# A change to a kernel

A Trainium2 kernel in raw Bass. Each change is traced through the code before it is run; then its result is given, and at the end why.

## The inputs

From the reference program:

~~~python
D_MODEL = 1024
BATCH = 1
SEQ = 256
DEPTH = 2
N_META = 16
GRID_W = 64
BLOCK = 128
FRONT_PAD = BLOCK - N_META
EPS = 1e-6
D_FF = 4 * D_MODEL
A_HEADS = 4
A_DK = 128
A_DV = 128
A_CHUNK = 64
A_CONV = 5
A_QKW = A_HEADS * A_DK
A_VW = A_HEADS * A_DV
B_HEADS = 8
B_KV = 2
B_HD = 64
B_WIN = 128
B_QW = B_HEADS * B_HD
B_KVW = B_KV * B_HD
C_HEADS = 8
C_KV = 2
C_HD = 128
C_QW = C_HEADS * C_HD
C_KVW = C_KV * C_HD
ROPE_THETA = 10000.0
MIX_AB = A_VW + B_QW
AB_SIZES = (A_QKW, A_QKW, A_VW, A_VW, 2 * A_HEADS, 2 * A_HEADS, B_QW, B_KVW, B_KVW)
IN_AB = sum(AB_SIZES)
IN_C = C_QW + 2 * C_KVW
N_MEM = 256
NEG_INF = -1e30
HEAD_DIM = 64
ROPE_DIM = HEAD_DIM // 4
ROPE_THETA_2 = 500000.0
A_HEADS_2 = 8
A_WIDTH = A_HEADS_2 * HEAD_DIM
MOBA_BLOCK = 256
MOBA_TOPK = 3
MOBA_QCHUNK = 32
B_GROUPS = 8
B_WIDTH = B_GROUPS * HEAD_DIM
GMLP_CHUNK = 128
GLA_HEADS = 4
GLA_DK = (D_MODEL // 2) // GLA_HEADS
GLA_DV = D_MODEL // GLA_HEADS
GLA_LOWRANK = 16
GLA_TAU = 16.0
GLA_CHUNK = 64
def setup_inputs(seed=0):
    out = dict(first_inputs(seed))
    for name, value in second_inputs(seed + 1).items():
        if name != "x":
            out[name + "_2"] = value
    return out
def setup_inputs(seed=0):
    import zlib
    import numpy as np
    out = dict(_drawn_inputs(seed))
    spreads = {}
    factors = {'attn_norm_g': 3.498,
     'a_out_norm_g': 5.881,
     'b_q_norm_g': 8.0,
     'b_k_norm_g': 8.0,
     'b_sink': 8.0,
     'c_q_norm_g': 8.0,
     'c_k_norm_g': 8.0,
     'norm_mix_2': 3.08,
     'norm_mem_q_2': 8.0,
     'norm_mem_kv_2': 8.0,
     'norm_ffn_2': 3.991,
     'ev_q_gain_2': 8.0,
     'ev_k_gain_2': 8.0,
     'ev_b_s_2': 8.0,
     'ev_ln_g_2': 8.0,
     'ev_ln_b_2': 8.0,
     'od_b_g_2': 8.0,
     'od_o_gain_2': 7.978,
     'xa_q_gain_2': 8.0,
     'xa_k_gain_2': 8.0}
    for name, (base, spread) in spreads.items():
        noise = np.random.default_rng([zlib.crc32(name.encode()), seed]).standard_normal(out[name].shape)
        drawn = base * np.exp(spread * noise) if base else spread * noise
        out[name] = jnp.asarray(drawn.astype(out[name].dtype))
    for name, factor in factors.items():
        out[name] = (out[name] * factor).astype(out[name].dtype)
    return out
~~~

## The kernel

This version passes the check below. Parts that the changes do not touch are left out, as marked.

~~~python
from contextlib import ExitStack
import numpy as np
import concourse.bass as bass
from concourse import mybir
F32, F32R, I32 = mybir.dt.float32, mybir.dt.float32r, mybir.dt.int32
ALU, ACT, AX = mybir.AluOpType, mybir.ActivationFunctionType, mybir.AxisListType
P = 128
D = 1024
KD = D // P
NMETA, SEQ, GRID_W = 16, 256, 64
T = NMETA + SEQ
REAL = slice(NMETA, T)
TILES = [(0, NMETA), (NMETA, NMETA + P), (NMETA + P, T)]
WINDOW = 128
BLOCK = 512
# ... lines 16 to 37 left out
    for base in (0, 64):
# ... lines 39 to 62 left out
    early = {}
# ... lines 64 to 73 left out
        at, place = 0, {}
# ... lines 75 to 80 left out
    def __init__(self, first, blocks, up=None, down=None, token_blocks=(), done=None):
        self.first, self.blocks, self.n, self.up, self.down = first, blocks, len(blocks), up, down
        self.token_blocks, self.done = token_blocks, done
def weight_plan(w):
    phases, at = {}, 0
# ... lines 86 to 89 left out
        phases[name] = Phase(at, blocks, **more)
# ... lines 91 to 129 left out
    for layer in range(2):
# ... lines 131 to 133 left out
LATE_ROWS = {"conv": 0, "a_out": 60, "b_q": 61, "b_k": 62, "c_q": 63, "c_k": 64, "ev_q": 65, "ev_k": 66,
             "xa_q": 67, "xa_k": 71, "od_o": 75, "od_b": 83}
# ... lines 136 to 140 left out
def program(nc, w, out):
    phases, n_blocks = weight_plan(w)
    (_, C), (_, E) = shape_constants()
    (cw, ew) = (sum(n for _, n in C.values()), sum(n for _, n in E.values()))
    with ExitStack() as ctx:
# ... lines 146 to 154 left out
        a_hi, a_lo = sb("a_hi", [P, KD, T], F32R), sb("a_lo", [P, KD, T], F32R)
        cst = sb("cst", [P, cw])
        early = sb("early", [P, KD * SEQ])
# ... lines 158 to 167 left out
        psum = [ctx.enter_context(nc.psum_tensor(f"ps{i}", [P, 512], F32)) for i in range(8)]
        tile_bank, b4, b5, b6, b7 = psum[:4], psum[4], psum[5], psum[6], psum[7]
# ... lines 170 to 192 left out
        hn_sq, hn_r, hn_n, hn_t = area(work, 0, 2, 512), area(work, 1024, 2, T), area(work, 1568, 2, T), area(work, 2112, 2, T)
# ... lines 194 to 196 left out
        gain_rows, late_rows = area(mx, 3 * D, P), area(mx, 3 * D + P, P)
# ... lines 198 to 216 left out
        a_log, dt_bias, sink = area(small, 256, 8), area(small, 264, 8), area(small, 272, 8)
# ... lines 218 to 229 left out
        wg1, wg2 = area(small, 300, KD, 16), area(mx, 13312, BLOCK)
# ... lines 231 to 234 left out
        x_in, ident_in, cst_in, gains_in, rows_in, misc_in, late_in, mem_in, ws_in, wg_in = (
            sem(n) for n in "x_in ident_in cst_in gains_in rows_in misc_in late_in mem_in ws_in wg_in".split())
# ... lines 237 to 240 left out
        operand_high, operand_split = sem("operand_high"), sem("operand_split")
# ... lines 242 to 245 left out
        hn_squared, hn_summed, hn_ln, hn_rs, hn_scaled = (
            sem(n) for n in "hn_squared hn_summed hn_ln hn_rs hn_scaled".split())
        hn_swapped, hn_roped, hn_gated = sem("hn_swapped"), sem("hn_roped"), sem("hn_gated")
        at_scored, at_biased, at_max, at_exp, at_prob = (
            sem(n) for n in "at_scored at_biased at_max at_exp at_prob".split())
        at_turned, at_copied, at_summed = sem("at_turned"), sem("at_copied"), sem("at_summed")
# ... lines 252 to 276 left out
        def quarter(part, b, q):
            return part[:, q].rearrange("p (k n) -> p k n", n=(2 if wide[b] else 1) * P)
        def attention_out(operand, x):
# ... lines 280 to 286 stand in the diff
            return 4 + 3 * i // 2, 4 + 3 * (i + 1) // 2
        def window_units():
# ... lines 289 to 293 left out
        DELTA_BANKS = ((b4, b5, b6, b7), tuple(tile_bank))
# ... lines 295 to 318 left out
        def first_of(name):
            return phases[name].first
        block = ctx.enter_context(nc.Block())
        @block.sync
        def _(sp):
            sp.dma_start(x_rows, w["x"][0].rearrange("(m p) d -> p m d", p=P)).then_inc(x_in, 16)
            for i, name in enumerate(("attn_norm_g", "mlp_norm_g", "norm_mix_2", "norm_mem_q_2", "norm_mem_kv_2", "norm_ffn_2")):
                sp.dma_start(gain_rows[16 * i:16 * i + 16], w[name].rearrange("l (k p) -> (l k) p", p=P))\
# ... lines 327 to 332 stand in the diff
                for into, width, source in loads:
                    chunks = source.shape[1]
                    slot = raw[:, b % 2]
                    if wide[b]:
                        target = slot.rearrange("p (k two) n -> p k (two n)", two=2)[:, 0:chunks]
                    else:
                        target = slot[:, 0:chunks, into:into + width]
                    sp.dma_start(target, source).then_inc(raw_in[b % 2], 16)
            for name, ph in phases.items():
# ... lines 342 to 349 left out
                        load(ph.first + i, ph.blocks[i])
                else:
                    for i, loads in enumerate(ph.blocks):
# ... lines 353 to 358 stand in the diff
            def split_ready(b, q, g=None):
                pe.wait_ge(low_split, looped(4 * b + q + 1, 4 * LOOP_BLOCKS, g))
            def transposed_tile(q, x, ts, bank, ready=None):
# ... lines 362 to 368 stand in the diff
                return mm
            def token_tile(q, n_quarters, n, x, ts, bank, at):
                for k in range(KD):
                    for i, (ux, wx) in enumerate(((0, w_hi), (0, w_lo), (1, w_hi))):
                        mm = pe.matmul(bank[:, at:at + n_quarters * n].rearrange("p (q n) -> p q n", n=n), x[ux][:, k, ts],
                                       wx[:, q:q + n_quarters, k * P:k * P + n],
                                       start=k == 0 and i == 0, stop=k == KD - 1 and i == 2)
# ... lines 376 to 379 left out
            def block_t(b, x, ts, ready=None, norm=None, then=None, g=None):
                for t in range(4):
                    if t == 2 and norm is not None:
                        norm_sum(norm)
                        if then is not None:
                            then()
                    tile_t(b, t, x, ts, ready if t == 0 else None, g)
            def tile_t(b, t, x, ts, ready=None, g=None):
                split_ready(b, t, g)
                bank_free(b, t, g)
                transposed_tile(t, x, ts, tile_bank[t], ready).then_inc(tile_summed, 1)
            def block_wide(b, unit, chunks, ts, ready, g=None):
                n = ts.stop - ts.start
                for t in range(8):
# ... lines 394 to 398 left out
                    for k in range(chunks):
                        if t == 0:
                            pe.wait_ge(operand_split, looped(ready + k + 1, 4 * LOOP_UNITS, g))
# ... lines 402 to 410 left out
            def tile_v(b, t, x, offset):
# ... lines 412 to 415 left out
                token_tile(t // 2 * 2, 2, P, x, slice(at_, at_ + P), tile_bank[t], 0).then_inc(tile_summed, 1)
# ... lines 417 to 434 left out
            ropes = [0]
            def hn_sum(u_, tiles, n, matrix):
                pe.wait_ge(hn_squared, u_ + 1)
# ... lines 438 to 443 left out
            def hn_swap(u_, r, n, swap):
                pe.wait_ge(hn_scaled, u_ + 1)
# ... lines 446 to 449 left out
            def head_norms(units, swap=None, between=None):
                base, r0 = hn[0], ropes[0]
                for i, (tiles, n, matrix) in enumerate(units):
                    hn_sum(base + i, tiles, n, matrix)
                    if swap is not None and i >= 1:
                        hn_swap(base + i - 1, r0 + i - 1, units[i - 1][1], swap)
                    if between is not None:
                        between(i)
                if swap is not None:
                    hn_swap(base + len(units) - 1, r0 + len(units) - 1, units[-1][1], swap)
                    ropes[0] += len(units)
                hn[0] += len(units)
            at = [0]
            def attention(units, following):
                base, split0, n = at[0], op[0], len(units)
# ... lines 465 to 472 left out
                def turn(i):
# ... lines 474 to 477 left out
                    for c, (rows, first, _) in enumerate(x["keys"]):
                        mm = pe.transpose((b6, b7)[v % 2][0:rows, c * P:c * P + x["nq"]],
                                          at_p[0:x["nq"], v % 3, first:first + rows], ident[0:x["nq"], 0:x["nq"]])
                    mm.then_inc(at_turned, 1)
                def values(i):
                    x, v = units[i], base + i
                    pe.wait_ge(at_copied, v + 1)
                    if i >= 3:
                        pe.wait_ge(operand_split, split0 + i - 2)
# ... lines 487 to 493 stand in the diff
                pe.wait_ge(tile_read, tile_at[first_of(following)])
                for k in range(n + 5):
# ... lines 496 to 498 left out
                        turn(k - 3)
                    if k >= 5:
# ... lines 501 to 512 stand in the diff
                    block_t(first + 1, u, ts, g=g)
                    block_wide(first + 2, 0, 4, ts, base, g)
                    block_t(first + 3, u, ts, g=g)
                    block_wide(first + 4, 1, 4, ts, base + 4, g)
                last = first + phases[name].n - 3
                block_t(last, u, ts)
                for i in (N_UNITS - 2, N_UNITS - 1):
# ... lines 520 to 526 stand in the diff
                    b += 1
                    if i % 2 == 0 and i >= 2:
                        block_wide(b, i // 2 - 1, 4, ts, base + 2 * i - 4)
# ... lines 530 to 538 stand in the diff
                    if i >= 2:
                        pe.wait_ge(M["d_copied"], i - 1)
                    if i == 0:
                        pe.wait_ge(hn_scaled, hn[0])
                    for h in range(A_HEADS):
                        mm = pe.transpose((b4, b5)[i % 2][0:e - s, h * P:(h + 1) * P],
                                          qkv[:, source + h, s:e], ident)
# ... lines 546 to 555 left out
                for c, (s, e) in enumerate(TILES):
# ... lines 557 to 559 left out
                    for d in range(2):
                        rows, kk, kq, _ = DELTA_BANKS[d]
# ... lines 562 to 653 left out
            def linear_attention(memory_tiles):
# ... lines 655 to 683 left out
                for c in range(4):
                    half, cs = slice(64 * (c % 2), 64 * (c % 2) + 64), slice(64 * c, 64 * c + 64)
# ... lines 686 to 689 left out
                    for h in range(4):
                        for r in range(2):
                            vs = slice((2 * h + r) * P, (2 * h + r + 1) * P)
# ... lines 693 to 722 left out
            for k in range(KD):
                ks = slice(k * P, (k + 1) * P)
                turn_rows(tile_bank, [(0, NMETA, meta_rows[0:NMETA, ks])]
                          + [(NMETA + m * P, P, x_rows[:, m, ks]) for m in range(2)])
            pe.wait_ge(turn_read, n_turn[0])
            def turn_late_rows():
                pe.wait_ge(rows_in, 16 * N_ROW_LOADS)
# ... lines 730 to 736 stand in the diff
            b = first_of("ab_kvb")
            for t in range(3):
                split_ready(b, t if t < 2 else 3)
                bank_free(b, t)
                transposed_tile(t, u, full, tile_bank[t]).then_inc(tile_summed, 1 if t < 2 else 2)
            pe.wait_ge(tile_read, tile_at[b + 1])
            for m, (s, e) in enumerate(TILES):
# ... lines 744 to 747 left out
            pe.wait_ge(hn_scaled, hn[0])
# ... lines 749 to 751 left out
            for m, h in window_units():
                lo, hi = TILES[m]
                half = slice(64 * (h % 2), 64 * (h % 2) + 64)
                g = h // 4
                units.append(dict(
# ... lines 757 to 770 stand in the diff
                    norm_turn(rs, [0, 16, 144])
            pe.wait_ge(mem_in, 16)
            for k in range(KD):
                turn_rows((b4, b5), [(m * P, P, mem_rows[:, m, k * P:k * P + P]) for m in range(2)])
            b = first_of("c_kv")
            for t in range(2):
                split_ready(b, t)
                bank_free(b, t)
                transposed_tile(t, u, slice(0, T), tile_bank[t]).then_inc(tile_summed, 1)
# ... lines 780 to 785 left out
            token_tile(2, 2, P, u, slice(0, P), tile_bank[3], 0).then_inc(tile_summed, 1)
# ... lines 787 to 791 left out
            pe.wait_ge(hn_roped, ropes[0])
            pe.wait_ge(tile_read, tile_at[b + 1])
            units = []
            for m in range(2):
                for h in range(8):
                    g = h // 4
                    units.append(dict(
# ... lines 799 to 808 stand in the diff
                    block_t(b, u, REAL, ready=ready, norm=REAL)
                    norm_turn(rs, [16, 144])
                    block_t(b + 1, u, REAL)
                    block_v(b + 2, u, NMETA)
                    block_t(b + 3, u, REAL)
# ... lines 814 to 823 left out
                pe.wait_ge(operand_split, op[0])
# ... lines 825 to 831 left out
                if layer == 0:
                    memory_tiles(0, 4)
                    head_norms([(1, SEQ, blk64)] * 8, table("swap_halves"), between=lambda i: memory_tiles(*ev_fill(i)))
                    pe.wait_ge(hn_roped, ropes[0])
                    units = []
                    for m in range(2):
                        for h in range(8):
                            half = slice(64 * (h % 2), 64 * (h % 2) + 64)
                            units.append(dict(
                                q=[mq[half, h // 2, m * P:m * P + P]], k=[mk[half, h // 2, 0:(m + 1) * P]], nq=P,
# ... lines 842 to 856 stand in the diff
                units = []
                for m in range(2):
                    for h in range(4):
                        units.append(dict(
                            q=[xq[:, 2 * h + c, m * P:m * P + P] for c in range(2)],
                            k=[xk[:, 2 * h + c] for c in range(2)], nq=P, nk=SEQ, parts=slice(0, P),
# ... lines 863 to 869 stand in the diff
        def _(act):
            op, fin, step = [0], [0], [0]
            def link(ins):
                step[0] += 1
                ins.then_inc(act_step, 1)
                act.wait_ge(act_step, step[0])
            def split_high(b, q, g=None):
# ... lines 877 to 882 left out
                act.activation(quarter(w_hi, b, q), raw_quarter(b, q), ACT.Copy).then_inc(high_split, 1)
# ... lines 884 to 891 left out
            def finish_chunk(k, norm, ready, ts, source=None):
# ... lines 893 to 895 left out
                act.wait_ge(*ready)
                act.activation(u_hi[:, k, ts], x, ACT.Copy, scale=gain(norm, k)).then_inc(operand_high, 1)
# ... lines 898 to 902 left out
            def norm_rs(target, n, scale=1.0 / D):
                norms[0] += 1
                act.wait_ge(norm_summed, norms[0])
                act.activation(target, b7[:, 0:n], ACT.Ln, bias=eps, scale=scale).then_inc(norm_ln, 1)
# ... lines 907 to 913 stand in the diff
                    v = base + i
                    act.wait_ge(*wait)
                    if v >= 2:
                        act.wait_ge(hn_summed, v - 1)
                    act.activation(hn_sq[:, v % 2, 0:columns], source, ACT.Square).then_inc(hn_squared, 1)
                def scale(i):
# ... lines 920 to 926 stand in the diff
                    act.wait_ge(hn_ln, v + 1)
                    act.activation(hn_r[:, v % 2, 0:tokens], hn_r[:, v % 2, 0:tokens], ACT.Exp, scale=-0.5)\
                        .then_inc(hn_rs, 1)
                square(0)
                for i in range(n):
                    if i + 1 < n:
                        square(i + 1)
                    scale(i)
                    if between is not None:
                        between(i)
                hn[0] += n
            at = [0]
            def attention(units):
                base, n = at[0], len(units)
# ... lines 941 to 953 left out
                def copy(i):
# ... lines 955 to 958 left out
                    rows = x["rows"]
                    c = 0
                    while c < len(rows):
# ... lines 962 to 964 left out
                        ins = act.activation(at_pt[0:rows[c], v % 2, c:e, 0:x["nq"]],
# ... lines 966 to 968 left out
                    ins.then_inc(at_copied, 1)
                def result(i):
                    x, v = units[i], base + i
                    act.wait_ge(at_summed, v + 1)
                    act.activation(attention_out(a_hi, x), attention_bank(x, v), ACT.Copy).then_inc(operand_high, 1)
# ... lines 974 to 987 left out
            def mlp_relu(name, norm, ts):
                first, base, f0 = phases[name].first, op[0], ff[0]
                def up(b, unit, g=None):
                    for t in range(4):
                        act.wait_ge(ff_ready, looped(f0 + 4 * unit + t + 1, 4 * LOOP_UNITS, g))
                        act.activation(a_hi[:, 4 * (unit % 2) + t, ts], ff_a[:, t % 2, ts], ACT.Copy).then_inc(operand_high, 1)
# ... lines 994 to 1061 left out
            act.wait_ge(hn_scaled, hn[0])
            for g in range(2):
                for half in range(2):
                    ins = act.activation(kdup[64 * half:64 * half + 64, g], kb[64 * g:64 * g + 64], ACT.Copy)
            ins.then_inc(M["kv_dup"], 1)
            act.wait_ge(misc_in, 16 * N_MISC_LOADS)
            attention([dict(nq=TILES[m][1] - TILES[m][0], nk=T, kind="window", head=h, rows=[16, P, P],
                            parts=slice(64 * (h % 2), 64 * (h % 2) + 64), chunks=slice(4 + h // 2, 5 + h // 2),
# ... lines 1070 to 1078 left out
            for i, (m, source) in enumerate(delta_turns()):
                n = TILES[m][1] - TILES[m][0]
                act.wait_ge(M["d_turned"], i + 1)
                act.activation((v_tok if source == 8 else k_tok)[0:n, m], (b4, b5)[i % 2][0:n, 0:4 * P].rearrange(
                    "p (h d) -> p h d", h=4), ACT.Copy).then_inc(M["d_copied"], 1)
# ... lines 1084 to 1086 left out
            for c, (s, e) in enumerate(TILES):
# ... lines 1088 to 1094 left out
                for level in range(1, n_levels(n)):
                    for d in range(2):
                        act.wait_ge(M["d_w"], step_at(c, level, d) + 1)
                        act.activation(wt[d][0:n, 0:4 * n], DELTA_BANKS[d][3][0:n, 0:4 * n], ACT.Copy)\
                            .then_inc(M["d_w_copied"], 1)
            act.wait_ge(tile_read, tile_at[phases["ab_qkvz"].first] + 16)
# ... lines 1101 to 1113 stand in the diff
            norm_rs(rs, T)
            mlp_relu("mlp0", "attn1", slice(0, T))
            norm_rs(rs, T)
            stream("c_q", nothing)
            for k in range(KD):
# ... lines 1119 to 1125 left out
            b = tile_at[phases["c_q"].first]
# ... lines 1127 to 1133 left out
            for layer in range(2):
                def memory_operand():
                    for k in range(KD):
                        act.activation(a_hi[:, k, 0:SEQ], memory[:, k], ACT.Copy, scale=gain(f"memkv{layer}", k))\
                            .then_inc(operand_high, 1)
# ... lines 1139 to 1143 left out
                if layer == 0:
# ... lines 1145 to 1161 left out
                    head_norms([(x[:, i], SEQ, 1.0 / 64, SEQ, (tile_read, first + 4 * j + i + 1))
                                for j, x in enumerate((mq, mk)) for i in range(4)],
                               between=lambda i: memory_tiles(*ev_fill(i)))
                    attention([dict(nq=P, nk=(m + 1) * P, kind="causal", rows=[P] * (m + 1),
                                    parts=slice(64 * (h % 2), 64 * (h % 2) + 64), chunks=slice(h // 2, h // 2 + 1),
# ... lines 1167 to 1172 left out
                    act.activation(g_var, g_var, ACT.Exp, scale=-0.5).then_inc(M["g_ln"], 1)
                    for c in range(2):
                        act.wait_ge(M["g_read"], c + 1)
                        act.activation(a_hi[:, 4:8, 16 + c * P:16 + (c + 1) * P], g_out(c), ACT.Copy)\
                            .then_inc(operand_high, 1)
# ... lines 1178 to 1227 left out
        def _(dve):
# ... lines 1229 to 1247 left out
            def low_part(target, source, high):
                op[0] += 1
                dve.wait_ge(operand_high, op[0])
                dve.tensor_tensor(target, source, high.bitcast(F32), ALU.subtract).then_inc(operand_split, 1)
            def finish_low(k, norm, ts, source=None):
                op[0] += 1
                dve.wait_ge(operand_high, op[0])
                dve.scalar_tensor_tensor(u_lo[:, k, ts], hidden[:, k, ts], gain(norm, k),
                                         u_hi[:, k, ts].bitcast(F32), ALU.mult, ALU.subtract).then_inc(operand_split, 1)
# ... lines 1257 to 1260 left out
            def turn_rs(target, n):
                turns[0] += 1
                dve.wait_ge(rs_turned, turns[0])
                dve.tensor_copy(target, b6[:, 0:n * P].rearrange("p (m c) -> p m c", c=P)[:, :, 0]).then_inc(rs_tok_ready, 1)
# ... lines 1265 to 1270 left out
            def scaled_tokens(target, t, gt, column):
                dve.wait_ge(tile_summed, gt + 1)
                dve.tensor_scalar(target, tile_bank[t][:, 0:HALF], column, None, ALU.mult).then_inc(tile_read, 1)
# ... lines 1274 to 1278 left out
            hn, ropes, gated = [0], [0], [0]
            def head_norms(units, rope=None, gate=None, ts=slice(0, T), between=None):
                base, r0, n = hn[0], ropes[0], len(units)
                chunk = [0]
                def scale(i):
                    sources, gains_, targets = units[i]
                    v = base + i
                    dve.wait_ge(hn_rs, v + 1)
                    if rope is not None and r0 + i >= 2:
                        dve.wait_ge(hn_swapped, r0 + i - 1)
                    for source, g, target in zip(sources, gains_, targets):
                        w_ = source.shape[1]
                        if rope is not None:
                            target = hn_n[:, (r0 + i) % 2, 0:w_]
                        ins = dve.scalar_tensor_tensor(target, source, g, hn_r[:, v % 2, 0:w_], ALU.mult, ALU.mult)
                    ins.then_inc(hn_scaled, 1)
                def rotate(i):
                    r, target = r0 + i, units[i][2][0]
                    w_ = target.shape[1]
                    cos, sin = rope[i]
                    dve.wait_ge(hn_scaled, base + i + 1)
                    dve.tensor_tensor(target, hn_n[:, r % 2, 0:w_], cos, ALU.mult)
# ... lines 1301 to 1333 stand in the diff
                base, n = at[0], len(units)
                def maximum(i):
                    x, v = units[i], base + i
                    q, s, nk = slice(0, x["nq"]), v % 2, x["nk"]
                    dve.wait_ge(at_scored, v + 1)
                    logits = (b4, b5)[s][q, 0:nk]
                    if x["kind"]:
                        if v >= 2:
                            dve.wait_ge(at_exp, v - 1)
                        if x["kind"] == "window":
                            ins = dve.scalar_tensor_tensor(at_s[q, s, 0:nk], x["bias"][q], x["slope"], logits,
                                                           ALU.mult, ALU.add)
                        else:
                            ins = dve.tensor_tensor(at_s[q, s, 0:nk], logits, x["bias"], ALU.add)
# ... lines 1348 to 1384 left out
            def mlp_relu(name, norm, ts):
                first, base, f0 = phases[name].first, op[0], ff[0]
                def low(unit, t, g):
                    k = 4 * (unit % 2) + t
                    dve.wait_ge(operand_high, looped(base + 4 * unit + t + 1, 4 * LOOP_UNITS, g))
                    dve.tensor_tensor(a_lo[:, k, ts], ff_a[:, t % 2, ts], a_hi[:, k, ts].bitcast(F32), ALU.subtract)\
                        .then_inc(operand_split, 1)
# ... lines 1392 to 1465 left out
            dve.tensor_scalar(col("b_q"), col("b_q"), 64.0 ** -0.5, None, ALU.mult)
            dve.tensor_scalar(col("c_q"), col("c_q"), 128.0 ** -0.5, None, ALU.mult)
            dve.tensor_scalar(col("ev_q"), col("ev_q"), 64.0 ** -0.5, None, ALU.mult)
            dve.tensor_scalar(late[:, LATE_ROWS["xa_q"]:LATE_ROWS["xa_q"] + 4],
                              late[:, LATE_ROWS["xa_q"]:LATE_ROWS["xa_q"] + 4], 256.0 ** -0.5, None,
                              ALU.mult).then_inc(turn_read, 1)
# ... lines 1472 to 1480 left out
                dve.wait_ge(tile_read, tile_at[phases["ab_qkvz"].first] + c + 1)
                link(dve.tensor_scalar(qkv[:, c], xa[:, c, 0:T], col("conv", c), None, ALU.mult))
                for j in range(1, 5):
                    ins = dve.scalar_tensor_tensor(qkv[:, c], xa[:, c, j:j + T], col("conv", 12 * j + c), qkv[:, c],
                                                   ALU.mult, ALU.add)
# ... lines 1486 to 1666 left out
            for layer in range(2):
# ... lines 1668 to 1748 left out
                else:
# ... lines 1750 to 1768 left out
                        dve.tensor_scalar(la[:, h], (b5, b6)[h % 2][:, 0:SEQ], col("od_b", h), None, ALU.add)\
# ... lines 1770 to 1779 left out
                    ins.then_inc(M["l_scan"], 1)
# ... lines 1781 to 1797 left out
                    for c in range(4):
# ... lines 1799 to 1801 left out
                        if c < 3:
                            dve.wait_ge(M["l_ds"], c + 1)
                            for half in range(2):
                                new = (b4, b5)[half][:].rearrange("p (h v) -> p h v", h=2)
                                part = l_state[:, 2 * half:2 * half + 2]
                                if c == 0:
                                    ins = dve.tensor_copy(part, new)
                                else:
# ... lines 1810 to 1813 left out
                                    ins = dve.tensor_tensor(part, part, new, ALU.add)
                            ins.then_inc(M["l_dsr"], 1)
# ... lines 1816 to 1818 left out
                    head_norms([([lo_t[:, 2 * h + r] for r in range(2)], [col("od_o", 2 * h + r) for r in range(2)],
                                 [lo_t[:, 2 * h + r] for r in range(2)]) for h in range(4)],
                               gate=[lr[:, c] for c in range(8)], ts=REAL)
# ... lines 1822 to 1830 left out
                for x, g, between in ((xk, "xa_k", second_xq), (xq, "xa_q", None)):
                    head_norms([([x[:, 2 * h + r] for r in range(2)], [col(g, 2 * layer + r) for r in range(2)],
                                 [x[:, 2 * h + r] for r in range(2)]) for h in range(4)], between=between)
                attention([dict(nq=P, nk=SEQ, kind=None, parts=slice(0, P), chunks=slice(2 * h, 2 * h + 2),
                                tokens=slice(16 + m * P, 16 + (m + 1) * P)) for m in range(2) for h in range(4)])
                residual(f"x_out{layer}", f"ffn{layer}", REAL)
                rms_ready()
                mlp_swiglu(f"swiglu{layer}", "mix1" if layer == 0 else None, REAL)
            closing(2 + 2 * KD)
# ... lines 1840 to 1865 stand in the diff
                    pool.wait_ge(norm_summed, n)
                for k in range(KD):
                    f = fin[0]
# ... lines 1869 to 1871 left out
                        pool.tensor_copy(square_sum[:, ts], squares[:, f % 2, ts]).then_inc(sum_added, 1)
                    else:
                        pool.wait_ge(sum_added, f)
# ... lines 1875 to 1880 stand in the diff
                    mask = early_table(f"level{level}")[0:n, 0:n].unsqueeze(1).to_broadcast([n, 4, n])
                    for d in range(2):
                        if level == 0:
# ... lines 1884 to 1896 left out
            def later(target, source):
                pool.dma_start(target, source).then_inc(late_in, 16)
# ... lines 1899 to 1905 left out
            pool.wait_ge(turn_read, 2 + 2 * KD)
# ... lines 1907 to 1913 left out
            pool.wait_ge(turn_read, 2 + 2 * KD + 4)
# ... lines 1915 to 1926 left out
    (tables, _), (early, _) = shape_constants()
# ... lines 1928 to 1934 left out
~~~

## The check

Each version is built for the chip and then run in the instruction-level simulator with its race detector on. The run must end, and the outputs must be finite and agree with the reference within bounds. A version can fail by a data race, a semaphore race, a deadlock, NaN or inf, wrong values, a read of memory that it has not written, or a refusal by the build. The simulator fills memory that was never written with NaN and refuses most reads of bytes that still belong to an earlier tile. The race detector takes semaphore waits and drains, with what follows from them, as order. Queue order serves between TensorE's matmuls and transposes, except in the row-tile case below; on another engine it does not order a compute instruction's write after an earlier compute instruction's read, whatever the distance. It also counts as data races, when nothing orders them, two engines on one PSUM bank and 32-partition quadrant, reads included; two matmuls from different row tiles of one tiling mode into one bank and quadrant; and two Pool instructions in which different Q7 cores both read or both write the same 16 partitions, the cores being counted from each operand's start partition. A wait on an engine's compute instruction covers its earlier compute instructions. Most reads of SBUF or PSUM bytes last written under another tensor's name are refused, padding included.

## Change 1, to the kernel above

~~~diff
--- before.py
+++ after.py
@@ -280,7 +280,7 @@
             return operand[x["parts"], x["chunks"], x["tokens"]]
         def attention_bank(x, v):
             n = x["chunks"].stop - x["chunks"].start
-            return tile_bank[v % 3][x["parts"], 0:n * P].rearrange("p (c q) -> p c q", q=P)[:, :, 0:x["nq"]]
+            return tile_bank[1 + v % 3][x["parts"], 0:n * P].rearrange("p (c q) -> p c q", q=P)[:, :, 0:x["nq"]]
         def g_out(c):
             return gt[:, c].rearrange("p (g i) -> p g i", g=4)
         def ev_fill(i):
@@ -327,6 +327,20 @@
                     .then_inc(gains_in, 16)
             sp.dma_start(meta_rows[0:NMETA], w["meta_tokens"]).then_inc(x_in, 16)
             sp.dma_start(ident, w["shape_tables"][:, 0:P]).then_inc(ident_in, 16)
+            def rows(target, at, n, source):
+                sp.dma_start(target[at:at + n], source).then_inc(rows_in, 16)
+            def late_parameters():
+                R = LATE_ROWS
+                rows(late_rows, R["conv"], 60, w["conv_w_a"].rearrange("o j (t p) -> (o j t) p", p=P))
+                for name, key in (("a_out", "a_out_norm_g"), ("c_q", "c_q_norm_g"), ("c_k", "c_k_norm_g")):
+                    rows(late_rows, R[name], 1, w[key])
+                for name, key in (("b_q", "b_q_norm_g"), ("b_k", "b_k_norm_g"), ("ev_q", "ev_q_gain_2"), ("ev_k", "ev_k_gain_2")):
+                    for half in range(2):
+                        rows(late_rows[:, 64 * half:64 * half + 64], R[name], 1, w[key])
+                for name, key in (("xa_q", "xa_q_gain_2"), ("xa_k", "xa_k_gain_2")):
+                    rows(late_rows, R[name], 4, w[key].rearrange("l (r p) -> (l r) p", p=P))
+                rows(late_rows, R["od_o"], 8, w["od_o_gain_2"].rearrange("o h (r p) -> (o h r) p", p=P))
+                rows(late_rows, R["od_b"], 4, w["od_b_g_2"].rearrange("o (r p) -> (o r) p", p=P))
             def load(b, loads, g=None):
                 if b >= 2:
                     sp.wait_ge(low_split, looped(4 * (b - 1), 4 * LOOP_BLOCKS, g))
@@ -353,6 +367,7 @@
                         load(ph.first + i, loads)
                         if ph.first + i == 0:
                             sp.dma_start(cst[:, P:cw], w["shape_tables"][:, P:cw]).then_inc(cst_in, 16)
+                            late_parameters()
         @block.tensor
         def _(pe):
             op = [0]
@@ -362,7 +377,7 @@
                 n = ts.stop - ts.start
                 for k in range(KD):
                     if ready is not None:
-                        pe.wait_ge(operand_split, ready + k + 1)
+                        pe.wait_ge(operand_split, ready[k])
                     for i, (wx, ux) in enumerate(((w_hi, 0), (w_hi, 1), (w_lo, 0))):
                         mm = pe.matmul(bank[:, 0:n], wx[:, q, k * P:(k + 1) * P], x[ux][:, k, ts],
                                        start=k == 0 and i == 0, stop=k == KD - 1 and i == 2)
@@ -487,7 +502,7 @@
                     nv = len(x["keys"][0][2])
                     for r in range(nv):
                         for c, (rows, _, vs) in enumerate(x["keys"]):
-                            mm = pe.matmul(tile_bank[v % 3][x["parts"], r * P:r * P + x["nq"]], vs[r],
+                            mm = pe.matmul(tile_bank[1 + v % 3][x["parts"], r * P:r * P + x["nq"]], vs[r],
                                            at_pt[0:rows, v % 2, c, 0:x["nq"]], start=c == 0,
                                            stop=c == len(x["keys"]) - 1)
                     mm.then_inc(at_summed, 1)
@@ -501,12 +516,11 @@
                         values(k - 5)
                 at[0] += n
                 op[0] += n
-            def out_product(name, ts):
-                pe.wait_ge(operand_split, op[0])
+            def out_product(name, ts, ready):
                 for i in range(phases[name].n):
-                    block_t(phases[name].first + i, a, ts)
+                    block_t(phases[name].first + i, a, ts, ready=ready if i == 0 else None)
             def mlp_relu(name, ts):
-                first, ready = phases[name].first, hidden_ready()
+                first, ready = phases[name].first, chunks_ready()
                 base = op[0]
                 block_t(first, u, ts, ready=ready, norm=ts)
                 with pe.Fori(0, (N_UNITS - 2) // LOOP_UNITS) as g:
@@ -520,7 +534,7 @@
                     block_wide(last + i - N_UNITS + 3, i, 4, ts, base + 4 * i)
                 op[0] += D_FF // P
             def mlp_swiglu(name, ts):
-                b, ready = phases[name].first, hidden_ready()
+                b, ready = phases[name].first, chunks_ready()
                 base = op[0]
                 for i in range(D_FF2 // HALF):
                     block_t(b, u, ts, ready=ready if i == 0 else None, norm=ts if i == 0 else None)
@@ -530,9 +544,9 @@
                         b += 1
                 block_wide(b, D_FF2 // UNIT, D_FF2 % UNIT // P, ts, base + D_FF2 // UNIT * 4)
                 op[0] += D_FF2 // P
-            def hidden_ready():
-                op[0] += KD
-                return op[0] - KD
+            def chunks_ready(n=KD):
+                op[0] += n
+                return [op[0] - n + k + 1 for k in range(n)]
             def gated_delta():
                 for i, (m, source) in enumerate(delta_turns()):
                     s, e = TILES[m]
@@ -730,7 +744,7 @@
                 turn_rows((b4,), [(0, N_LATE_ROWS, late_rows[0:N_LATE_ROWS])])
             full = slice(0, T)
             pe.wait_ge(cst_in, 16)
-            block_t(first_of("ab_qkvz"), u, full, ready=hidden_ready(), norm=full, then=turn_late_rows)
+            block_t(first_of("ab_qkvz"), u, full, ready=chunks_ready(), norm=full, then=turn_late_rows)
             for i in range(1, 4):
                 block_t(first_of("ab_qkvz") + i, u, slice(0, T))
             block_t(first_of("ab_qb"), u, slice(0, T))
@@ -757,14 +771,14 @@
                     q=[qb[half, h // 2, lo:hi]], k=[kdup[half, g]], nq=hi - lo, nk=T, parts=half,
                     keys=[(e - s, s, [vb[0:e - s, c, 64 * g:64 * g + 64]]) for c, (s, e) in enumerate(TILES)]))
             attention(units, "ab_out")
+            window_ready = op[0]
             pe.wait_ge(M["silu_done"], 12)
             head_norms([(1, T, ones)] * 8)
             gated_delta()
             head_norms([(1, T, ones)] * 4)
-            op[0] += 4
-            out_product("ab_out", slice(0, T))
+            out_product("ab_out", full, chunks_ready(4) + [window_ready] * 4)
             mlp_relu("mlp0", full)
-            ready = hidden_ready()
+            ready = chunks_ready()
             for i in range(2):
                 block_t(first_of("c_q") + i, u, REAL, ready=ready if i == 0 else None, norm=full if i == 0 else None)
                 if i == 0:
@@ -799,10 +813,10 @@
                         q=[qc[:, h, m * P:m * P + P]], k=[kc[:, g]], nq=P, nk=T, parts=slice(0, P),
                         keys=[(e - s, s, [vc[0:e - s, c, g * P:g * P + P]]) for c, (s, e) in enumerate(TILES)]))
             attention(units, "c_out")
-            out_product("c_out", REAL)
+            out_product("c_out", REAL, [op[0] - 7 + h for h in range(8)])
             mlp_relu("mlp1", REAL)
             for layer in range(2):
-                ready = hidden_ready()
+                ready = chunks_ready()
                 name = ("ev_in", "od_in")[layer]
                 b = first_of(name)
                 if layer == 0:
@@ -842,15 +856,17 @@
                                 nk=(m + 1) * P, parts=half,
                                 keys=[(P, c * P, [mv[:, c, 64 * h:64 * h + 64]]) for c in range(m + 1)]))
                     attention(units, "mix_out0")
+                    ready = [op[0] - 6 + 2 * k for k in range(4)]
                     spatial_gating()
                     op[0] += 2
+                    ready += [op[0]] * 4
                 else:
                     linear_attention(memory_tiles)
                     head_norms([(2, SEQ, ones)] * 4)
-                    op[0] += 8
-                out_product(f"mix_out{layer}", REAL)
+                    ready = chunks_ready()
+                out_product(f"mix_out{layer}", REAL, ready)
                 b = first_of(f"xq{layer}")
-                block_t(b, u, REAL, ready=hidden_ready(), norm=REAL)
+                block_t(b, u, REAL, ready=chunks_ready(), norm=REAL)
                 head_norms([(2, SEQ, ones)] * 4, between=lambda t: tile_t(b + 1, t, u, REAL))
                 head_norms([(2, SEQ, ones)] * 4)
                 pe.wait_ge(hn_scaled, hn[0])
@@ -863,7 +879,7 @@
                             keys=[(P, c * P, [xv[:, c, (2 * h + r) * P:(2 * h + r + 1) * P] for r in range(2)])
                                   for c in range(2)]))
                 attention(units, f"x_out{layer}")
-                out_product(f"x_out{layer}", REAL)
+                out_product(f"x_out{layer}", REAL, [op[0] - 3 + k // 2 for k in range(KD)])
                 mlp_swiglu(f"swiglu{layer}", REAL)
             closing()
         @block.scalar
@@ -907,7 +923,7 @@
                 act.wait_ge(norm_ln, norms[0])
                 act.activation(target, target, ACT.Exp, scale=-0.5).then_inc(rs_ready, 1)
             hn = [0]
-            def head_norms(units, between=None):
+            def head_norms(units, between=None, used=lambda v, i: (hn_scaled, v - 1)):
                 base, n = hn[0], len(units)
                 def square(i):
                     source, columns, _, tokens, wait = units[i]
@@ -920,7 +936,9 @@
                     _, _, mean, tokens, _ = units[i]
                     v = base + i
                     act.wait_ge(hn_summed, v + 1)
-                    if v >= 2:
+                    if i >= 2:
+                        act.wait_ge(*used(v, i))
+                    elif v >= 2:
                         act.wait_ge(hn_scaled, v - 1)
                     act.activation(hn_r[:, v % 2, 0:tokens], (b4, b5)[v % 2][:, 0:tokens], ACT.Ln, bias=eps,
                                    scale=mean).then_inc(hn_ln, 1)
@@ -1101,13 +1119,17 @@
             act.activation(za, za, ACT.Silu).then_inc(M["silu_r"], 1)
             log_and_exp()
             def gated_norms(units, chunk_of):
-                head_norms(units)
-                for c in chunk_of:
-                    gated[0] += 1
-                    act.wait_ge(hn_gated, gated[0])
-                    act.activation(a_hi[:, c, gts], hn_t[:, (gated[0] - 1) % 2, 0:gts.stop - gts.start], ACT.Copy)\
-                        .then_inc(operand_high, 1)
-                    op[0] += 1
+                chunks, g0, per = list(chunk_of), gated[0], len(chunk_of) // len(units)
+                def high(i):
+                    for c in chunks[i * per:(i + 1) * per]:
+                        gated[0] += 1
+                        act.wait_ge(hn_gated, gated[0])
+                        act.activation(a_hi[:, c, gts], hn_t[:, (gated[0] - 1) % 2, 0:gts.stop - gts.start], ACT.Copy)\
+                            .then_inc(operand_high, 1)
+                        op[0] += 1
+                head_norms(units, between=lambda i: high(i - 1) if i else None,
+                           used=lambda v, i: (hn_gated, g0 + (i - 1) * per))
+                high(len(units) - 1)
             gated, gts = [0], slice(0, T)
             gated_norms([(o_delta[:, h], T, 1.0 / P, T, (M["d_o_read"], 6)) for h in range(4)], range(4))
             residual("ab_out", "mlp0", slice(0, T))
@@ -1301,33 +1323,45 @@
                     dve.wait_ge(hn_swapped, r + 1)
                     link(dve.tensor_tensor(hn_t[:, r % 2, 0:w_], (b6, b7)[r % 2][:, 0:w_], sin, ALU.mult))
                     dve.tensor_tensor(target, target, hn_t[:, r % 2, 0:w_], ALU.add).then_inc(hn_roped, 1)
+                def gate_source(i):
+                    dve.wait_ge(hn_squared, base + i + 1)
+                    sources, gains_, targets = units[i]
+                    for k, (source, g, target) in enumerate(zip(sources, gains_, targets)):
+                        ins = dve.scalar_tensor_tensor(target, source, g, gate[i * len(sources) + k], ALU.mult, ALU.mult)
+                    ins.then_inc(hn_scaled, 1)
                 def gates(i):
                     dve.wait_ge(hn_scaled, base + i + 1)
+                    dve.wait_ge(hn_rs, base + i + 1)
                     for target in units[i][2]:
                         c = gated[0]
                         if chunk[0] >= 2:
                             dve.wait_ge(operand_split, op[0])
                         w_ = target.shape[1]
-                        dve.tensor_tensor(hn_t[:, c % 2, 0:w_], target, gate[chunk[0]], ALU.mult).then_inc(hn_gated, 1)
+                        dve.tensor_tensor(hn_t[:, c % 2, 0:w_], target, hn_r[:, (base + i) % 2, 0:w_], ALU.mult)\
+                            .then_inc(hn_gated, 1)
                         gated[0] += 1
                         chunk[0] += 1
                         if chunk[0] >= 2:
                             low(chunk[0] - 2, c - 1)
                 def low(k, c):
                     low_part(a_lo[:, k, ts], hn_t[:, c % 2, 0:ts.stop - ts.start], a_hi[:, k, ts])
-                for i in range(n):
-                    scale(i)
-                    if rope is not None and i >= 1:
-                        rotate(i - 1)
-                    if between is not None:
-                        between(i)
-                if rope is not None:
-                    rotate(n - 1)
-                    ropes[0] += n
                 if gate is not None:
+                    gate_source(0)
                     for i in range(n):
+                        if i + 1 < n:
+                            gate_source(i + 1)
                         gates(i)
                     low(chunk[0] - 1, gated[0] - 1)
+                else:
+                    for i in range(n):
+                        scale(i)
+                        if rope is not None and i >= 1:
+                            rotate(i - 1)
+                        if between is not None:
+                            between(i)
+                    if rope is not None:
+                        rotate(n - 1)
+                        ropes[0] += n
                 hn[0] += n
             at = [0]
             def attention(units):
@@ -1840,26 +1874,6 @@
         @block.gpsimd
         def _(pool):
             fin = [0]
-            def rows(target, at, n, source):
-                pool.dma_start(target[at:at + n], source).then_inc(rows_in, 16)
-            R = LATE_ROWS
-            rows(late_rows, R["conv"], 60, w["conv_w_a"].rearrange("o j (t p) -> (o j t) p", p=P))
-            for name, key in (("a_out", "a_out_norm_g"), ("c_q", "c_q_norm_g"), ("c_k", "c_k_norm_g")):
-                rows(late_rows, R[name], 1, w[key])
-            for name, key in (("b_q", "b_q_norm_g"), ("b_k", "b_k_norm_g"), ("ev_q", "ev_q_gain_2"), ("ev_k", "ev_k_gain_2")):
-                for half in range(2):
-                    rows(late_rows[:, 64 * half:64 * half + 64], R[name], 1, w[key])
-            for name, key in (("xa_q", "xa_q_gain_2"), ("xa_k", "xa_k_gain_2")):
-                rows(late_rows, R[name], 4, w[key].rearrange("l (r p) -> (l r) p", p=P))
-            rows(late_rows, R["od_o"], 8, w["od_o_gain_2"].rearrange("o h (r p) -> (o h r) p", p=P))
-            rows(late_rows, R["od_b"], 4, w["od_b_g_2"].rearrange("o (r p) -> (o r) p", p=P))
-            def misc(target, source):
-                pool.dma_start(target, source).then_inc(misc_in, 16)
-            misc(early[:, 0:ew], w["early_tables"])
-            misc(a_log, w["a_log"].rearrange("o d h -> (o d h)").partition_broadcast(P))
-            misc(dt_bias, w["dt_bias"].rearrange("o d h -> (o d h)").partition_broadcast(P))
-            misc(sink, w["b_sink"].rearrange("o h -> (o h)").partition_broadcast(P))
-            misc(wg1, w["od_w_g1_2"][0].rearrange("(k p) r -> p k r", p=P))
             def add_squares(ts=slice(0, T)):
                 n = fin[0] // KD
                 if n >= 1:
@@ -1875,6 +1889,13 @@
                         pool.tensor_tensor(square_sum[:, ts], square_sum[:, ts], squares[:, f % 2, ts], ALU.add)\
                             .then_inc(sum_added, 1)
             add_squares()
+            def misc(target, source):
+                pool.dma_start(target, source).then_inc(misc_in, 16)
+            misc(early[:, 0:ew], w["early_tables"])
+            misc(a_log, w["a_log"].rearrange("o d h -> (o d h)").partition_broadcast(P))
+            misc(dt_bias, w["dt_bias"].rearrange("o d h -> (o d h)").partition_broadcast(P))
+            misc(sink, w["b_sink"].rearrange("o h -> (o h)").partition_broadcast(P))
+            misc(wg1, w["od_w_g1_2"][0].rearrange("(k p) r -> p k r", p=P))
             for c, (s, e) in enumerate(TILES):
                 n = e - s
                 for level in range(n_levels(n)):
~~~

### Trace

1. The hunks in order.
- Attention result banks go from `tile_bank[v % 3]` to `tile_bank[1 + v % 3]`, in `attention_bank` and in `values`.
- The `late_rows` loads move from the Pool queue to SP, behind `cst`; semaphore `rows_in`.
- `transposed_tile` waits `ready[k]` instead of `ready + k + 1`.
- `out_product` takes a list and drops its whole wait on `operand_split`.
- `hidden_ready` becomes `chunks_ready`, which returns a list.
- `ab_out`, `c_out`, `mix_out*` and `x_out*` get per-chunk counts.
- ACT `head_norms` gets `used`; `gated_norms` interleaves `high`.
- DVE gets `gate_source`, and `gates` now multiplies by `hn_r`.
- Pool issues the `misc` loads after `add_squares()`.

2. Banks. Is bank 3 free when attention takes it? Before its loop PE does `pe.wait_ge(tile_read, tile_at[first_of(following)])`, which covers every earlier streamed tile on all four banks. Reuse is unit i over unit i-3: `operand_split >= split0 + i - 2`, so unit 3 waits for split0+1, unit 0's low part. The rotation is still of period 3. ACT reads through `attention_bank`. The DVE reader's lines are left out; the shared helper serves it if it is called there.

3. After window attention, `gated_delta` writes banks 0 to 3 as `DELTA_BANKS[1]`. Could it overwrite bank 3 before it is read? PE first waits `hn_scaled, hn[0]` at i == 0, and those DVE scales come after the attention low parts on DVE. A wait on an engine's compute instruction covers its earlier compute instructions. ACT's part is covered through `hn_squared` in `head_norms`. Ordered.

4. Out product. Tile 0 of the first block writes bank 0, while attention may still be read from banks 1, 2 and 3. Tile 1 writes bank 1 only after tile 0 has waited for all eight entries. The largest entry is the last count: `c_out` k=7 gives op, `x_out` k=7 gives op-3+3 = op, and `mix_out0` ends in op. All attention banks are then read.

5. Counts. `c_out`: 16 units, chunk h last written by unit 8+h, count op-16+9+h = op-7+h. Match. `mix_out0`: chunk k by heads 2k and 2k+1, last unit index 9+2k, count op-16+10+2k = op-6+2k; taken before the +2. Match for k=0..3; chunks 4 to 7 take both gating splits. `x_out`: 8 units, chunk pair h by unit 4+h, count op-8+5+h = op-3+h. Match. `ab_out`: chunks 0..3 take op+1..op+4, chunks 4..7 take `window_ready`, already lower. `chunks_ready()` gives op-8+k+1, the old value.

6. For `ab_out`, can bank 0 still belong to the delta rule when chunk 0 is ready? The gated square waits `M["d_o_read"], 6`, three tiles by two directions, so the outputs were read before any `operand_high` of this phase. Closed. For `mix_out0`, bank 0 is now written before the gating splits. Which banks `spatial_gating` uses is in left-out lines; nothing printed puts it on bank 0 or bank 3. That stays open.

7. DVE `gate_source(i)` overwrites the source in place (`lo_t` is both source and target). It waits `hn_squared >= base+i+1`, so ACT's Square has read it. The gate (`za` after Silu) was written by ACT before `square(0)`, which the same wait covers. All operands are SBUF fp32 of one width (T, or SEQ for `lr`), and the scalar is `[P,1]`. The product source·g·gate·rs is the old product in another order.

8. `hn_scaled` now rises before `hn_r` is read. Who reuses `hn_r`? ACT `scale(i)` for i >= 2 waits `hn_gated >= g0 + (i-1)*per`: i=2, per=1 gives g0+1, unit 0 gated; i=3 gives g0+2; with per=2, i=2 gives g0+2, both chunks of unit 0. For i<2 the predecessors are ordinary units. The norm after a gated one uses `hn_scaled` alone, but ACT has already waited in `high(len(units) - 1)` for the last `hn_gated`. Closed.

9. Deadlock, per=1. ACT: square 0, square 1, scale 0; square 2, scale 1, high 0; square 3, scale 2, high 1; scale 3, high 2; high 3. DVE: source 0, source 1, gates 0; source 2, gates 1, low 0; source 3, gates 2, low 1; gates 3, low 2, low 3. gates 1 needs scale 1; low 0 needs high 0, which needs gates 0; source 3 needs square 3, which comes before high 1, and high 1 needs gates 1. No cycle. per=2: low 0 falls inside gates 0 and needs the first chunk of high 0, after scale 1, which needs only `hn_summed` and `hn_scaled >= base`. high 0's second chunk needs hn_gated g0+2, given before low 0. Last trip: gates 3 makes chunk 7, low 6, then low 7; ACT `high(3)` supplies both. No cycle.

10. `hn_t` reuse: chunk 2 waits `operand_split, op[0]`, which is low 0, and that waited for ACT's read. Chunks 0 and 1 follow DVE's own `hn_scaled` wait, which covers earlier DVE reads.

11. `a_hi` is now written earlier. In layer 1 PE's memory tiles read `a_hi`; they are issued inside `linear_attention`, before the norm sums. `high(0)` follows a wait on `hn_summed` of this norm, and matmuls complete in program order by the Trainium skill's TensorE page. Ordered.

12. Row loads on SP: issued after block 0's load and without a wait, before `load(1)`. `turn_late_rows` runs at tile 2 of block 0, needing of the weight stream only block 0's quarters, so no cycle. The copies are fp32 to fp32, legal from SP by the DMA page, the targets and count are unchanged, and `rows_in` belongs to these loads.

13. Pool `misc` after `add_squares()`: the first squares need hidden columns and ACT. The printed ACT wait on `misc_in` comes much later, before the window attention, so no wait points back. No printed consumer drops its wait.

14. Forecast: no printed line yields a fault. The riskiest new access is the `hn_r` read in `gates` against the next `scale`, closed by `act.wait_ge(*used(v, i))`. What remains is the unseen bank choice of `spatial_gating`, which would show as a data race. A pass is expected.

Verdict before the run: it passes the check (chance of passing: 77 in 100).

### Result

The version passed the check.

## Why change 1 passed

A near version failed with a data race:

~~~text
PsumBankConflict: PSUM bank conflict (core 0): Activation READ(ps0) and the earlier PE WRITE(ps0) both use PSUM bank 0, partitions 0-31, and nothing orders them: the earlier instruction is PE instruction #3526 and engine Activation is only synchronized with PE instructions through #3524.
Prior Instruction I-3904 :  PE Matmult out=[dt.float32@ps0_set:[[512, 128], [1, 256]]] in=[dt.float32r@a_lo_set+16:[[2176, 128], [1, 256]], dt.float32r@w_hi_set:[[4096, 128], [1, 128]]] start_tensor_calc=False stop_tensor_calc=False tile_size=(128, 128) tile_position=(0, 0) 
[cut]
~~~

From that version to this one:

~~~diff
--- before.py
+++ after.py
@@ -281,5 +281,5 @@
         def attention_bank(x, v):
             n = x["chunks"].stop - x["chunks"].start
-            return tile_bank[v % 3][x["parts"], 0:n * P].rearrange("p (c q) -> p c q", q=P)[:, :, 0:x["nq"]]
+            return tile_bank[1 + v % 3][x["parts"], 0:n * P].rearrange("p (c q) -> p c q", q=P)[:, :, 0:x["nq"]]
         def g_out(c):
             return gt[:, c].rearrange("p (g i) -> p g i", g=4)
@@ -503,5 +503,5 @@
                     for r in range(nv):
                         for c, (rows, _, vs) in enumerate(x["keys"]):
-                            mm = pe.matmul(tile_bank[v % 3][x["parts"], r * P:r * P + x["nq"]], vs[r],
+                            mm = pe.matmul(tile_bank[1 + v % 3][x["parts"], r * P:r * P + x["nq"]], vs[r],
                                            at_pt[0:rows, v % 2, c, 0:x["nq"]], start=c == 0,
                                            stop=c == len(x["keys"]) - 1)
~~~

The easiest place to break is the first tile of an `out_product`. It no longer waits for `op[0]`; it starts on `ready[0]`, for example `op[0] - 3` after the `x_out` attention, when three results may still be unread. Tile 0 always writes `tile_bank[0]`.

With `tile_bank[v % 3]`, one of any three consecutive units sits in bank 0, so its ScalarE copy in `result` (`attention_bank(x, v)`) can meet the product's matmuls. The near version's message shows this: a PE write of ps0 reading `a_lo` at +16 over 256 columns, the `REAL` range of chunk 0 with `w_hi`, against an Activation read of ps0. The pair is likely an early chunk of a product against a late attention result; the message does not say which product.

`tile_bank[1 + v % 3]` keeps results in banks 1 to 3. Tile 1, the first to touch bank 1, follows all eight `ready[k]` waits of tile 0, and the largest entry covers the last attention split, hence every bank read. The deciding rule is one bank and quadrant, two engines, nothing ordering them. It comes from the message and the Trainium skill's PSUM page, which gives `PSUM_COLLISION` for it.

On a chip. No chip run of this version is shown, and a pass in the simulator leaves that open.

The trace in hindsight. The forecast was right. Step 4 decided it: bank 0 lies outside the attention rotation, and banks 1 to 3 wait for the whole list. Step 5's counts recompute correctly: `op[0] - 7 + h`, `op[0] - 6 + 2k` and `op[0] - 3 + h`. Steps 3, 6 and 7 rest partly on left-out lines: the VectorE order before `gated_delta`, the `d_o_read` increments and the writer of `lr`. Step 6 left open the banks of `spatial_gating`; the pass settles that for the checker, as it does the unseen VectorE reader in step 2. Step 14's choice of the `hn_r` read as riskiest missed that the bank move carried the most risk, though step 4 had closed it.

To carry over. When one whole wait before a product is split into per-chunk waits, check which PSUM bank the product's first tile writes against the results still unread at the smallest of those counts, since the dropped wait may also have guarded the banks.
